# One block with delta-rule, RWKV, linear-recurrent and gated feed-forward sublayers

A Trainium2 kernel in Tile, and a series of changes to it. Each change is traced through the code, then its result is given.

The kernel runs a mixer made of four delta-rule groups and four RWKV groups, then a feed-forward, a linear-recurrent and a second feed-forward sublayer, on two halves of 512 tokens. In the mixer each group has three generators (inputs, first, second), and `together` interleaves the second part of one group, the first part of the next and the inputs of the one after. Most weights and activations go to the tensor engine as F32R high and low pairs, with three products for each k step summed in PSUM. Every tile belongs to a tag with a fixed number of buffers, and PSUM is divided into `mm=2, es=1, sa=3, sb=2`, eight banks in all. Semaphores come from the dependencies that the scheduler records, and a tile waits for a slot of its tag until all accesses to an earlier holder have finished.

## The inputs

The reference program's inputs, by name, type and shape:

~~~text
x: float32 [1, 1024, 1024]
c: float32 [1, 1024]
norm_pre: float32 [2, 2, 1024]
norm_post: float32 [2, 2, 1024]
ada_w: float32 [2, 2, 1024, 3072]
ada_b: float32 [2, 2, 3072]
ffn_w_gate: float32 [2, 1024, 2816]
ffn_w_up: float32 [2, 1024, 2816]
ffn_w_down: float32 [2, 2816, 1024]
mix_w_in: float32 [1, 1024, 3848]
mix_w_out: float32 [1, 1024, 1024]
gdn_conv_w: float32 [1, 4, 1536]
gdn_a_log: float32 [1, 4]
gdn_dt_bias: float32 [1, 4]
gdn_norm_w: float32 [1, 128]
rwkv_mu: float32 [1, 1792]
rwkv_w0: float32 [1, 512]
rwkv_w2: float32 [1, 64, 512]
rwkv_a0: float32 [1, 512]
rwkv_a2: float32 [1, 64, 512]
rwkv_g2: float32 [1, 128, 512]
rwkv_k_k: float32 [1, 512]
rwkv_k_a: float32 [1, 512]
rwkv_r_k: float32 [1, 8, 64]
rwkv_ln_w: float32 [1, 512]
rwkv_ln_b: float32 [1, 512]
lru_w_in: float32 [1, 1024, 2048]
lru_conv_w: float32 [1, 4, 1024]
lru_conv_b: float32 [1, 1024]
lru_wa: float32 [1, 4, 256, 256]
lru_ba: float32 [1, 1024]
lru_wx: float32 [1, 4, 256, 256]
lru_bx: float32 [1, 1024]
lru_lambda: float32 [1, 1024]
lru_w_out: float32 [1, 1024, 1024]
~~~

## The kernel

This version passes the check below. Parts that the changes do not touch are left out, as marked.

~~~python
import math
from contextlib import ExitStack
from itertools import chain
import numpy as np
import concourse.bass as bass
import concourse.tile as tile
from concourse import mybir
from concourse._compat import with_exitstack
F32 = mybir.dt.float32
F32R = mybir.dt.float32r
F16 = mybir.dt.float16
BF16 = mybir.dt.bfloat16
AF = mybir.ActivationFunctionType
ALU = mybir.AluOpType
PSUM = bass.MemoryType.PSUM
DRAM = bass.MemoryType.DRAM
T, D, DFF = 1024, 1024, 2816
TH = 512
KD = D // 128
NF = DFF // 128
NORM_EPS = 1e-6
GN_EPS = 64e-5
EXPM05 = math.exp(-0.5)
MIX0 = 14
COUNTS = ((33, 24, 13), (25, 28, 25))
F_BANKS = ("mm", "mm", "es", "sb", "sa", "sa", "sa", "sb")
M_BANKS = ("mm", "mm", "es", "sa", "mm", "mm", "es", "sa")
G_TAGS = ("p",) * 6 + ("s1",) * 4 + ("cy",) * 6 + ("ar",) * 2 + ("s2",) * 2 + ("e",) * 2
NC32 = 832
G_LEVELS = 7
R_LEVELS = 6
NC16 = 128 + 64 + G_LEVELS * 128 + R_LEVELS * 64 + 512
def make_constants():
    p = np.arange(128)[:, None]
    f = np.arange(128)[None, :]
    f64 = np.arange(64)[None, :]
    q = p % 64
    ident = (p == f)
    ones = np.ones((128, 128))
    blk = (p // 64 == f // 64)
    incl = (p <= f)
    below = (p > f)
    bk = np.concatenate([q < f64, q <= f64], 1)
    i64 = (q == f64)
    reset = np.broadcast_to(np.arange(512)[None, :] % 64 != 0, (128, 512))
    parts = [ident, ones, blk, incl, below, bk, i64]
    lev = [ident, i64]
    for n in range(G_LEVELS):
        s = 1 << n
        lev.append((p // (2 * s) == f // (2 * s)) & ((p // s) % 2 == 1) & ((f // s) % 2 == 0))
    for n in range(R_LEVELS):
        s = 1 << n
        lev.append((q // (2 * s) == f64 // (2 * s)) & ((f64 // s) % 2 == 1) & ((q // s) % 2 == 0))
    return np.concatenate([np.asarray(a, np.float32) for a in parts + lev + [reset]], 1)
class Block:
    def __init__(self, ctx, tc, a, out, dbg=None):
        self.ctx, self.tc, self.nc, self.a, self.out = ctx, tc, tc.nc, a, out
        self.dbg = dbg or {}
        self.n = 0
        self.run()
    def nm(self, s):
        self.n += 1
        return f"{s}_{self.n}"
    def pool(self, name, space=None):
        if space is None:
            return self.ctx.enter_context(self.tc.tile_pool(name=name, bufs=1))
        return self.ctx.enter_context(self.tc.tile_pool(name=name, bufs=1, space=space))
    def t(self, tag, shape, dt=F32, bufs=None):
        return self.pools[tag][0].tile(list(shape), dt, name=self.nm(tag), tag=tag, bufs=bufs or self.pools[tag][1])
    def tags(self, pool, **bufs):
        for k, b in bufs.items():
            self.pools[k] = (pool, b)
    def mm(self, out, lhsT, rhs, start=True, stop=True):
        self.nc.tensor.matmul(out, lhsT=lhsT, rhs=rhs, start=start, stop=stop)
    def tr(self, out, in_, n=128):
        self.nc.tensor.transpose(out, in_, self.ident[:n, :n])
    def act(self, out, in_, func, bias=0.0, scale=1.0, accum_out=None):
        if accum_out is not None:
            return self.nc.scalar.activation(out, in_, func, bias=bias, scale=scale, accum_out=accum_out)
        return self.nc.scalar.activation(out, in_, func, bias=bias, scale=scale)
    def split(self, full, tag, eng=None):
        hi, lo = self.pair(tag)
        self.nc.vector.tensor_copy(hi, full)
        (eng or self.nc.vector).tensor_tensor(lo, full, hi, ALU.subtract)
        return hi, lo
    def rsqrt(self, ps, scale, eps_col, tag="e"):
        n = ps.shape[-1]
        s = self.t(tag, [128, n])
        self.act(s, ps, AF.Identity, bias=eps_col, scale=scale)
        y = self.t(tag, [128, n])
        self.act(y, s, AF.Abs_reciprocal_sqrt)
        q = self.t(tag, [128, n])
        self.act(q, y, AF.Square)
        self.nc.vector.scalar_tensor_tensor(s, s, -0.5, q, ALU.mult, ALU.mult)
        self.nc.vector.scalar_tensor_tensor(q, s, 1.5, y, ALU.add, ALU.mult)
        return q
    def load_w(self, w, c0, nk=KD, n=128, tag=None):
# ... lines 98 to 100 left out
        for k0 in range(0, nk, step):
            m = min(step, nk - k0)
            wf = self.t("wf", [128, step, n])[:, :m]
            nc.sync.dma_start(wf, w[k0 * 128:(k0 + m) * 128, c0:c0 + n].rearrange("(k p) c -> p k c", p=128))
            wh = self.t(tag or "wh", [128, step, n], F32R)[:, :m]
            wl = self.t(tag or "wl", [128, step, n], F32R)[:, :m]
            nc.scalar.copy(wh, wf)
            (nc.gpsimd if self.pool_lo else nc.vector).tensor_tensor(wl, wf, wh, ALU.subtract)
            out += [(wh[:, k], wl[:, k]) for k in range(m)]
        return out
    def now(self, steps):
        while True:
            try:
                next(steps)
            except StopIteration as e:
                return e.value
    def together(self, tasks):
        done = [0] * len(tasks)
        left = list(range(len(tasks)))
        out = [None] * len(tasks)
        while left:
            j = min(left, key=lambda j: done[j] / tasks[j][1])
            try:
                next(tasks[j][0])
                done[j] += 1
            except StopIteration as e:
                out[j] = e.value
                left.remove(j)
        self.counts = done
        return out
    def gemm_fm(self, ps, w, xs):
        self.now(self.gemm_steps(ps, w, xs))
    def gemm_steps(self, ps, w, xs):
        nk = len(xs)
        for k in range(nk):
            (wh, wl), (xh, xl) = w[k], xs[k]
            self.mm(ps, wh, xh, start=(k == 0), stop=False)
            self.mm(ps, wh, xl, start=False, stop=False)
            self.mm(ps, wl, xh, start=False, stop=(k == nk - 1))
            yield
    def run(self):
        nc, a = self.nc, self.a
        self.pools = {}
        self.bg = iter(())
        self.pool_lo = False
        self.c = self.pool("const")
        main = self.pool("main")
        self.tags(main, wf=2, wh=3, wl=3, ht=16, yx=9, sm1=6, ss=8, e=8, jk=1)
        psum = self.pool("psum", PSUM)
        self.tags(psum, mm=2, es=1, sa=3, sb=2)
        x1, x2, x3, mT = [self.dram(n) for n in ("x1", "x2", "x3", "mT")]
        with ExitStack() as self.ctx:
            self.tags(self.pool("start"), a0=6, k0=12, k1=1)
            self.setup_columns()
            xs = self.normed(a["x"][0], 0, True)
            hs, AB = self.first_h(xs)
            self.setup_constants()
            self.mixer_params(a["mix_w_in"][0])
        with ExitStack() as self.ctx:
            self.tags(self.pool("work"), p=12, ar=2, s1=8, h16=6, cy=12, s2=4, ch=6, sg=2, gp=4, st=2, gb=2, ad=3, egc=3,
                      **{f"S{i}": 1 for i in range(8)})
            hs, AB, late = self.mixer(a["x"][0], x1, mT, hs, AB)
            self.layers(hs, AB, x1, x2, x3, late)
    def pair(self, tag):
        if tag == "ar":
            u = self.t(tag, [128, 2, 512], F32R)
            return u[:, 0], u[:, 1]
        return self.t(tag, [128, 512], F32R), self.t(tag, [128, 512], F32R)
    def tick(self, n=1):
        for _ in range(n):
            next(self.bg, None)
    def drain(self):
        for _ in self.bg:
            pass
    def dram(self, name):
        return self.ctx.enter_context(self.tc.tile_pool(name="d" + name, bufs=1, space=DRAM)).tile([T, D], F32, name=name)
    def setup_constants(self):
        nc, a, c = self.nc, self.a, self.c
        k16 = c.tile([128, NC16], F16, name="k16")
        for j in range(0, NC16, 512):
            n = min(512, NC16 - j)
            st = self.t("k0", [128, 512])
            nc.sync.dma_start(st[:, :n], a["consts"][:, NC32 + j:NC32 + j + n])
# ... lines 184 to 190 left out
    def setup_columns(self):
# ... lines 192 to 195 left out
        k32 = c.tile([128, 448], F32, name="k32")
        nc.sync.dma_start(k32[:, 0:128], a["consts"][:, 0:128])
        nc.sync.dma_start(k32[:, 128:448], a["consts"][:, 512:NC32])
        kr = c.tile([128, 384], F32R, name="kr")
# ... lines 200 to 207 left out
        sc = c.tile([128, 8], F32, name="sc")
# ... lines 209 to 237 left out
        cols = c.tile([128, 384], F32, name="cols")
# ... lines 239 to 245 left out
        dv = c.tile([128, 64], F32, name="dv")
# ... lines 247 to 276 left out
    def softplus(self, x, n):
        nc = self.nc
        y = self.t("sm1", [128, n])
        self.act(y, x, AF.Abs)
        self.act(y, y, AF.Exp, scale=-1.0)
        l = self.softplus_rest(y, n)
        nc.vector.scalar_tensor_tensor(l, x, 0.0, l, ALU.max, ALU.add)
        return l
    def first_h(self, xs):
        nc = self.nc
        ab = self.c.tile([128, 32], F32, name="ab00")
        A, B = ab[:, 16:24], ab[:, 0:8]
# ... lines 289 to 303 left out
        def rest(cb):
            acc, row = sums.pop(cb)
            self.ada_sum(ab, acc, cb, 0, 0, row)
# ... lines 307 to 316 left out
    def ada_add(self, acc, st, k):
        nc = self.nc
        if k == 0:
            nc.vector.tensor_scalar(acc, st, self.sc[:, 0:1], 0.0, ALU.mult, ALU.add)
        else:
            nc.vector.scalar_tensor_tensor(acc, st, self.sc[:, k:k + 1], acc, ALU.mult, ALU.add)
    def ada_sum(self, ab, acc, cb, l, s, row=None):
        nc = self.nc
        nb = self.adab(l, s)
        ps = self.t("es", [128, 512])
        for m in range(4):
            self.mm(ps[:, m:m + 1], acc[:, m * 128:(m + 1) * 128], self.ones[:, 0:1], stop=row is None)
            if row is not None:
                self.mm(ps[:, m:m + 1], row[0:1, m * 128:(m + 1) * 128], self.ones[0:1, 0:1], start=False)
        nc.vector.tensor_tensor(ab[:, cb * 4:cb * 4 + 4], ps[:, 0:4], nb[:, cb * 4:cb * 4 + 4], ALU.add)
        if cb in (2, 3):
            o = 4 * cb - 8
            nc.vector.scalar_tensor_tensor(ab[:, 16 + o:20 + o], ab[:, 8 + o:12 + o], 1.0, self.pre(l, s)[:, o:o + 4], ALU.add, ALU.mult)
    def ada_steps(self, l, s, tag, blocks, res, gtag):
        nc, a = self.nc, self.a
        w = a["ada_w"][l, s]
        if 0 in blocks:
            ab = self.c.tile([128, 32], F32, name=f"ab{l}{s}")
# ... lines 340 to 364 left out
    def load_x(self, x, t, tag="yx"):
        out = []
        for j in range(2):
            u = self.t(tag, [128, 512])
            self.nc.sync.dma_start(u, x[t * 128:(t + 1) * 128, j * 512:(j + 1) * 512])
            out.append(u)
        return out
    def rstd(self, ss):
        nc = self.nc
        r = self.t("sm1", [128, 1])
        nc.vector.tensor_tensor(r, ss[:, 0:1], ss[:, 1:2], ALU.add)
        nc.vector.tensor_scalar(r, r, 1.0 / D, NORM_EPS, ALU.mult, ALU.add)
        nc.gpsimd.tensor_tensor(r, r, self.mhalf[:, 0:1], ALU.pow)
        return r
    def square_sum(self, x, col):
        self.act(self.t("jk", [128, 512], BF16), x, AF.Square, accum_out=col)
    def normed(self, x, h, by_act=False):
        nc = self.nc
        xs = []
# ... lines 384 to 395 left out
        return xs
    def to_h(self, xs, A, B, ks=range(KD), banks=("mm",), spread=False):
        nc = self.nc
        hs = []
        for k in ks:
            ps = self.t(banks[k % len(banks)], [128, 512])
            for t in range(4):
                self.tr(ps[:, t * 128:(t + 1) * 128], xs[t][k // 4][:, (k % 4) * 128:(k % 4) * 128 + 128])
            full = self.t("e", [128, 512])
            self.act(full, ps, AF.Identity, bias=B[:, k:k + 1], scale=A[:, k:k + 1])
            hs.append(self.split(full, "ht", nc.gpsimd if spread and k % 2 else None))
        return hs
    def prenorm(self, x, h, A, B):
        return self.to_h(self.normed(x, h), A, B)
    def down(self, lhs, w, h, x_in, x_out, Gb, banks, xtag="yx", last=False):
        nc = self.nc
        nk = w.shape[0] // 128
# ... lines 413 to 415 left out
        def prod(ps, g, w, t, k):
            (gh, gl), (wh, wl) = g, w
            sl = slice(t * 128, (t + 1) * 128)
            self.mm(ps, gh[:, sl], wh, start=(k == 0), stop=False)
            self.mm(ps, gh[:, sl], wl, start=False, stop=False)
            self.mm(ps, gl[:, sl], wh, start=False, stop=(k == nk - 1))
        def scaled(t, half):
            self.square_sum(ps[t], ss[t][:, half:half + 1])
            y = self.t("yx", [128, 512])
            nc.vector.tensor_tensor(y, ps[t], Gb[half], ALU.mult)
            ys[t][half] = y
        def finish(t):
            r = self.rstd(ss[t])
            xt = xs[t] if xs else self.load_x(x_in, 4 * h + t)
            for j in range(2):
                nc.vector.scalar_tensor_tensor(xt[j], ys[t][j], r, xt[j], ALU.mult, ALU.add)
                nc.sync.dma_start(x_out[(4 * h + t) * 128:(4 * h + t + 1) * 128, j * 512:(j + 1) * 512], xt[j])
# ... lines 433 to 470 left out
    def lru(self, h, hs):
# ... lines 472 to 475 left out
        E = lambda: self.t("e", [128, 512])
        if h == 0:
# ... lines 478 to 480 left out
            self.cp = self.c.tile([128, 32], F32, name="cp")
# ... lines 482 to 485 left out
            self.carry = self.c.tile([128, 8], F32, name="carry")
        def branch(b):
            out = []
            for m in (2 * b, 2 * b + 1):
                ps = self.now(self.proj(w, 1024 + 128 * m, hs))
                cv = self.with_tail(ps, m, h)
                y = self.conv(ps, cv, lambda j: col["lru_conv_w"][:, 8 * j + m:8 * j + m + 1], col["lru_conv_b"][:, m:m + 1], "cy")
                out.append((y, self.split(y, "s1")))
            return out
        ys = []
        nxt = branch(0)
        for b in range(4):
# ... lines 498 to 518 left out
            for i, m in enumerate(ms):
                stt(xb[i], gs[i], 1.0, xb[i], ALU.add, ALU.mult)
                self.act(gs[i], rs[i], AF.Exp, scale=self.cp[:, m:m + 1], bias=self.cp[:, m:m + 1])
                self.act(rs[i], rs[i], AF.Tanh, scale=self.cp[:, 8 + m:9 + m], bias=self.cp[:, 8 + m:9 + m])
            for r, g in zip(rs, gs):
                stt(r, g, 1.0, r, ALU.add, ALU.mult)
                stt(g, r, 2.0, r, ALU.add, ALU.mult)
                self.act(g, g, AF.Sqrt, scale=-1.0)
            for i, m in enumerate(ms):
                r, g = rs[i], gs[i]
                stt(xb[i], xb[i], 0.5, g, ALU.mult, ALU.mult)
                ts(r, r, 1.0, 0.0, ALU.add, ALU.add)
                nc.vector.tensor_tensor_scan(g, r, xb[i], 0.0 if h == 0 else self.carry[:, m:m + 1], ALU.mult, ALU.add)
                if h == 0:
                    nc.vector.tensor_copy(self.carry[:, m:m + 1], g[:, 511:512])
                stt(g, g, 0.5, zs[i], ALU.mult, ALU.mult)
                ys.append(self.split(g, "p" if m < 6 else "ar"))
        return ys, a["lru_w_out"][0]
    def layers(self, hs, AB, x1, x2, x3, late):
        out = self.out[0]
        subs = [(lambda h, hs: self.ffn(0, h, hs), x1, x2), (self.lru, x2, x3), (lambda h, hs: self.ffn(1, h, hs), x3, out)]
        ids = [(0, 1), (1, 0), (1, 1)]
        res = [dict() for _ in subs]
        for n, (body, x_in, x_out) in enumerate(subs):
            if n == 0:
                self.bg = chain(self.ada_steps(0, 1, "ad", (4, 5), res[0], "st"), self.ada_steps(1, 0, "ad", range(6), res[1], "gb"))
            else:
                self.bg = self.ada_steps(*ids[n + 1], "ad", range(6), res[n + 1], "st") if n + 1 < len(subs) else iter(())
            for h in range(2):
                self.pool_lo = n == 1
                gs, wd = body(h, hs)
                self.pool_lo = False
                if h == 0:
                    late()
                    hs = self.prenorm(x_in, 1, *AB)
                elif n + 1 < len(subs):
                    self.drain()
                    AB = res[n + 1]["A"], res[n + 1]["B"]
                    hs = self.prenorm(x_out, 0, *AB)
                self.down(lambda k: gs[k], wd, h, x_in, x_out, res[n]["G"], F_BANKS if n or h else F_BANKS[4:] + F_BANKS[:4],
                          "p", n + 1 == len(subs) and h == 1)
                late = lambda: None
    def mixer(self, x, x_out, mT, hs, AB):
        nc, a, c = self.nc, self.a, self.c
        w = a["mix_w_in"][0]
        self.tails = c.tile([128, 26, 3], F32, name="tails")
        r0, r1 = {}, {}
        self.bg = chain(self.ada_steps(0, 0, "ad", (4, 5), r0, "gb"), self.ada_steps(0, 1, "ad", range(4), r1, None))
        self.S = {}
        self.pool_lo = True
        groups = [(h, i) for h in range(2) for i in (0, 4, 1, 5, 2, 6, 3, 7)]
        one, two = {}, {}
        half = {}
        def inputs(n, hs):
            h, i = groups[n]
            if i == 0:
                if h:
                    hs = self.prenorm(x, h, *AB)
                self.hs = hs
                half["sc"] = self.gdn_scalars(hs)
                yield
            if i < 4:
                return (yield from self.gdn(w, hs, half["sc"], i, h))
            if i == 4:
                half["lora"] = yield from self.rwkv_lora(w, hs, h)
            return (yield from self.rwkv(w, hs, *half["lora"], i - 4, h))
        def second(n, steps):
            h, i = groups[n]
            o = yield from steps
            nc.sync.dma_start(mT[i * 128:(i + 1) * 128, h * 512:(h + 1) * 512], o)
            if "o" in self.dbg:
                nc.sync.dma_start(self.dbg["o"][i * 128:(i + 1) * 128, h * 512:(h + 1) * 512], o)
        self.hs = hs
        for n in range(len(groups) + 2):
            if n == len(groups):
                hs = self.prenorm(x_out, 0, *AB)
            if n == MIX0:
                self.drain()
                self.mix_out(0, x, x_out, mT, r0["G"], M_BANKS)
                AB = r1["A"], r1["B"]
            tasks, kinds = [], []
            if n >= 2:
                kind = groups[n - 2][1] >= 4
                tasks.append((second(n - 2, two.pop(n - 2)()), COUNTS[kind][2]))
                kinds.append(2)
            if 1 <= n <= len(groups):
                kind = groups[n - 1][1] >= 4
                tasks.append((one.pop(n - 1)(), COUNTS[kind][1]))
                kinds.append(1)
            if n < len(groups):
                kind = groups[n][1] >= 4
                tasks.append((inputs(n, self.hs), COUNTS[kind][0]))
                kinds.append(0)
            for kind, res in zip(kinds, self.together(tasks)):
                if kind == 1:
                    two[n - 1] = res
                elif kind == 0:
                    one[n] = res
            if "counts" in self.dbg:
                print(n, kinds, self.counts)
        self.pool_lo = False
        return hs, AB, lambda: self.mix_out(1, x, x_out, mT, r0["G"], F_BANKS)
    def mix_out(self, h, x, x_out, mT, Gb, banks):
        nc = self.nc
        def lhs(k):
            u = self.t("e", [128, 512])
            nc.sync.dma_start(u, mT[k * 128:(k + 1) * 128, h * 512:(h + 1) * 512])
            return self.split(u, "p" if h == 0 else "ht")
        self.down(lhs, self.a["mix_w_out"][0], h, x, x_out, Gb, banks)
    def mixer_params(self, w):
        nc, a, c = self.nc, self.a, self.c
        g2 = c.tile([128, 512], F32, name="g2")
        nc.sync.dma_start(g2, a["rwkv_g2"][0])
        w2a2 = c.tile([128, 512], F32, name="w2a2")
        nc.sync.dma_start(w2a2[0:64], a["rwkv_w2"][0])
        nc.sync.dma_start(w2a2[64:128], a["rwkv_a2"][0])
        wab = c.tile([128, KD, 8], F32, name="wab")
        nc.sync.dma_start(wab, w[:, 2048:2056].rearrange("(k p) c -> p k c", p=128))
        wabr = c.tile([128, 2, KD, 8], F32R, name="wabr")
        nc.vector.tensor_copy(wabr[:, 0], wab)
        nc.vector.tensor_tensor(wabr[:, 1], wab, wabr[:, 0], ALU.subtract)
        hd = c.tile([128, 16], F32, name="hd")
        nc.sync.dma_start(hd[:, 0:4], a["gdn_a_log"][0].partition_broadcast(128))
        nc.sync.dma_start(hd[:, 4:8], a["gdn_dt_bias"][0].partition_broadcast(128))
        self.act(hd[:, 8:12], hd[:, 0:4], AF.Exp)
        self.g2, self.w2a2, self.wabr, self.hd = g2, w2a2, wabr, hd
    def with_tail(self, ps, idx, h):
        nc = self.nc
        cv = self.t("e", [128, 515])
        if h == 0:
            nc.vector.memset(cv[:, 0:3], 0.0)
        else:
            nc.vector.tensor_copy(cv[:, 0:3], self.tails[:, idx, :])
        self.act(cv[:, 3:515], ps, AF.Copy)
        if h == 0:
            nc.vector.tensor_copy(self.tails[:, idx, :], cv[:, 512:515])
        return cv
    def proj(self, w, c0, hs):
        ps = self.t("mm", [128, 512])
        yield from self.gemm_steps(ps, self.load_w(w, c0), hs)
        self.tick()
        return ps
    def conv(self, ps, cv, wcol, bias=0.0, tag="e"):
        nc = self.nc
        y = self.t(tag, [128, 512])
        self.act(y, ps, AF.Identity, scale=wcol(3), bias=bias)
        for j in range(3):
            nc.vector.scalar_tensor_tensor(y, cv[:, j:j + 512], wcol(j), y, ALU.mult, ALU.add)
        return y
    def head_sum(self, x, mat, scale=1.0, tag="e", bank="es", more=None):
        q = self.t(tag, [128, 512])
        self.act(q, x, AF.Square, scale=scale)
        if more is not None:
            self.nc.gpsimd.tensor_tensor(q, q, more, ALU.add)
        ps = self.t(bank, [128, 512])
        self.mm(ps, mat, q)
        return ps
    def gdn_scalars(self, hs):
        nc = self.nc
        ps = self.t("mm", [128, 512])
        wh, wl = self.wabr[:, 0], self.wabr[:, 1]
        for k in range(KD):
            self.mm(ps[0:8], wh[:, k], hs[k][0], start=(k == 0), stop=False)
            self.mm(ps[0:8], wh[:, k], hs[k][1], start=False, stop=False)
            self.mm(ps[0:8], wl[:, k], hs[k][0], start=False, stop=(k == KD - 1))
        ab = self.t("e", [128, 512])
        nc.vector.tensor_copy(ab[0:8], ps[0:8])
        pt = self.t("es", [128, 512])
        for t in range(4):
            self.tr(pt[:, t * 8:t * 8 + 8], ab[0:8, t * 128:(t + 1) * 128], 8)
        o = self.t("sg", [128, 8, 16])
        x = o[:, 0, :]
        v = lambda r: r.rearrange("p (t h) -> p t h", h=4)
        pv = pt[:, 0:32].rearrange("p (t c) -> p t c", c=8)
        bc = lambda r: r.unsqueeze(1).to_broadcast([128, 4, 4])
        nc.vector.tensor_tensor(v(x), pv[:, :, 0:4], bc(self.hd[:, 4:8]), ALU.add)
        self.act(v(o[:, 1, :]), pv[:, :, 4:8], AF.Tanh, scale=0.5)
        sp = self.softplus(x, 16)
        nc.vector.scalar_tensor_tensor(v(x), v(sp), -1.0, bc(self.hd[:, 8:12]), ALU.mult, ALU.mult)
        nc.vector.tensor_scalar(o[:, 1, :], o[:, 1, :], 0.5, 0.5, ALU.mult, ALU.add)
        pg = self.t("es", [128, 512])
        self.mm(pg[:, 0:16], self.incl, x)
        self.mm(pg[:, 16:32], self.below, x)
        self.mm(pg[:, 32:48], self.ones, x)
        self.act(o[:, 2:5, :].rearrange("p a b -> p (a b)"), pg[:, 0:48], AF.Exp)
        nc.vector.scalar_tensor_tensor(o[:, 5, :], o[:, 1, :], -1.0, o[:, 2, :], ALU.mult, ALU.mult)
        nc.vector.tensor_scalar(o[:, 6, :], o[:, 1, :], 0.5, 0.0, ALU.mult, ALU.add)
        self.gp = [self.t("gp", [128, 16], F32R) for _ in range(2)]
        nc.vector.tensor_copy(self.gp[0], x)
        nc.vector.tensor_tensor(self.gp[1], x, self.gp[0], ALU.subtract)
        return o
    def gdn(self, w, hs, sc, i, h):
        q = yield from self.gdn_inputs(w, hs, i, h)
        gp = self.gp
        def first():
            c = yield from self.gdn_first(q, sc, gp, i)
            return lambda: self.gdn_second(q, sc, c, i, h)
        return first
    def gdn_inputs(self, w, hs, i, h):
# ... lines 718 to 741 left out
        nc.vector.scalar_tensor_tensor(o, th, 1.0, z, ALU.add, ALU.mult)
        out.append(o)
        return out
    def inverse(self, im, lev, nlev, first, one16, one32, prod, shape, tags):
        nc = self.nc
        pv = lambda ps: ps.rearrange("p (c n) -> p c n", n=shape[2])
        X = Z = None
        for n in range(nlev):
            lv = self.t("h16", shape, F16)
            nc.gpsimd.tensor_tensor(lv, first, lev[n].unsqueeze(1).to_broadcast(shape), ALU.mult)
            last = n == nlev - 1
            pw = self.t("sa", [128, 512])
            if n == 0:
                prod(pw, lv, None)
                yield
                X = self.t("h16", shape, F16)
                nc.vector.tensor_tensor(X, one16, pv(pw), ALU.subtract)
                Z = self.t("h16", shape, F16)
# ... lines 760 to 763 left out
            Y = self.t("h16", shape, F16)
            nc.vector.tensor_tensor(Y, one16, pv(pw), ALU.subtract)
            px = self.t("sa", [128, 512])
            prod(px, Z, Y)
            pz = self.t("sa", [128, 512])
            prod(pz, Y, Z)
            yield
            X = self.t(tags[0] if last else "h16", shape, F32 if last else F16)
            Z = self.t(tags[1] if last else "h16", shape, F32 if last else F16)
            nc.scalar.copy(X, pv(px))
            nc.vector.tensor_copy(Z, pv(pz))
        pr = self.t("sa", [128, 512])
        prod(pr, im, X)
        yield
        R = self.t("s1", shape)
        nc.vector.tensor_tensor(R, one32, pv(pr), ALU.subtract)
        return X, Z, R
    def gdn_first(self, q, sc, gp, i):
        nc = self.nc
        qT, kT, vT, zT = q
        S4 = [128, 4, 128]
        tl = lambda x, t: x[:, t * 128:(t + 1) * 128]
        fl = lambda x: x.rearrange("p t n -> p (t n)")
        pv = lambda ps: ps.rearrange("p (t n) -> p t n", n=128)
        bc = lambda x: x.unsqueeze(1).to_broadcast(S4)
        s = lambda row, t: sc[:, row, 4 * t + i:4 * t + i + 1]
        bank = lambda: self.t("sa", [128, 512])
        gm = self.t("s1", S4)
        for t in range(4):
            nc.vector.tensor_scalar(gm[:, t], self.below, s(0, t), 0.0, ALU.mult, ALU.add)
        pe = bank()
        self.mm(pe, self.incl, fl(gm))
        yield
        e = self.t("s1", S4)
        self.act(e, pv(pe), AF.Exp)
        nc.vector.tensor_tensor(e, e, bc(self.below), ALU.mult)
        pp = bank()
        for t in range(4):
            self.mm(tl(pp, t), tl(kT, t), tl(kT, t))
        yield
        for t in range(4):
            nc.vector.scalar_tensor_tensor(e[:, t], tl(pp, t), s(1, t), e[:, t], ALU.mult, ALU.mult)
        im = self.t("s1", S4)
        nc.gpsimd.tensor_tensor(im, e, bc(self.ident), ALU.add)
        def prod(ps, x, y):
            for t in range(4):
                self.mm(tl(ps, t), x[:, t], self.id16 if y is None else y[:, t])
        Z, X, R = yield from self.inverse(im, self.glev, G_LEVELS, e, bc(self.id16), bc(self.ident), prod, S4, ("cy", "s1"))
        pz = bank()
        prod(pz, X, R)
        yield
        nc.vector.tensor_tensor(Z, Z, pv(pz), ALU.add)
        pet = bank()
        for t in range(4):
            self.mm(tl(pet, t), gm[:, t], self.incl)
        yield
        et = self.t("cy", S4)
        self.act(et, pv(pet), AF.Exp)
        nc.vector.tensor_tensor(et, et, bc(self.incl), ALU.mult)
        pb = bank()
        for t in range(4):
            for j in range(2):
                self.mm(tl(pb, t), gp[j][:, 4 * t + i:4 * t + i + 1].to_broadcast([128, 128]), self.inclr, start=(j == 0), stop=(j == 1))
        yield
        qe = self.t("cy", S4)
        self.act(qe, pv(pb), AF.Exp)
        nc.vector.tensor_tensor(qe, qe, pv(qT), ALU.mult)
        pq = bank()
        for t in range(4):
            self.mm(tl(pq, t), tl(kT, t), tl(qT, t))
        yield
        nc.vector.tensor_tensor(et, pv(pq), et, ALU.mult)
        pk = bank()
        for t in range(4):
            self.tr(tl(pk, t), tl(kT, t))
        yield
        kd = self.t("cy", S4)
        for t in range(4):
            self.act(kd[:, t], tl(pk, t), AF.Copy, scale=s(3, t))
        pvv = bank()
        for t in range(4):
            self.tr(tl(pvv, t), tl(vT, t))
        yield
        bv = self.t("cy", S4)
        for t in range(4):
            self.act(bv[:, t], tl(pvv, t), AF.Copy, scale=s(6, t))
        return Z, et, qe, kd, bv
    def gdn_second(self, q, sc, carry, i, h):
        nc = self.nc
        qT, kT, vT, zT = q
        Z, et, qe, kd, bv = carry
        tl = lambda x, t: x[:, t * 128:(t + 1) * 128]
        s = lambda row, t: sc[:, row, 4 * t + i:4 * t + i + 1]
        o = self.t("s2", [128, 512])
        if h == 0:
            S = self.t(f"S{i}", [128, 128])
            nc.vector.memset(S, 0.0)
            self.S[i] = S
        for t in range(4):
            S = self.S[i]
            pc = self.t("sb", [128, 512])
            self.mm(pc[:, 0:128], tl(kT, t), S)
            yield
            rhs = self.t("ch", [128, 128])
            nc.vector.scalar_tensor_tensor(rhs, pc[:, 0:128], s(5, t), bv[:, t], ALU.mult, ALU.add)
            self.mm(pc[:, 128:256], Z[:, t], rhs)
            yield
            vn = self.t("ch", [128, 128])
            nc.vector.tensor_copy(vn, pc[:, 128:256])
            po = self.t("sb", [128, 512])
            self.mm(po[:, 0:128], kd[:, t], vn)
            self.mm(po[:, 128:256], S, qe[:, t], stop=False)
            self.mm(po[:, 128:256], vn, et[:, t], start=False)
            nc.vector.scalar_tensor_tensor(S, S, s(4, t), po[:, 0:128], ALU.mult, ALU.add)
            self.act(tl(o, t), po[:, 128:256], AF.Copy)
            yield
        qq = self.t("s2", [128, 512])
        self.act(qq, qT, AF.Square, scale=128 * NORM_EPS ** 0.5)
        ss = self.head_sum(o, self.ones, 1.0, "s2", "sb", qq)
        r = self.rsqrt(ss, 1.0 / 128, self.eps[512 * NORM_EPS ** 2], "s2")
        nc.vector.tensor_tensor(o, o, r, ALU.mult)
        nc.vector.tensor_tensor(o, o, zT, ALU.mult)
        return o
    def shifted(self, ps, idx, j, h, tag):
        nc = self.nc
        cv = self.with_tail(ps, idx, h)
        y = self.t(tag, [128, 512])
        self.act(y, ps, AF.Identity, scale=self.omu[:, j:j + 1])
        nc.vector.scalar_tensor_tensor(y, cv[:, 2:514], self.col["rwkv_mu"][:, j:j + 1], y, ALU.mult, ALU.add)
        return y
    def rwkv_lora(self, w, hs, h):
        nc = self.nc
        wdad = self.shifted((yield from self.proj(w, 2056 + 1536, hs)), 24, 12, h, "st")
        self.act(wdad[0:64], wdad[0:64], AF.Tanh)
        sgd = self.shifted((yield from self.proj(w, 2056 + 1664, hs)), 25, 13, h, "st")
        self.act(sgd, sgd, AF.Tanh, scale=0.5)
        nc.vector.tensor_scalar(sgd, sgd, 0.5, 0.5, ALU.mult, ALU.add)
        return sgd, wdad
    def rwkv_inputs(self, w, hs, sgd, wdad, p, h):
        nc = self.nc
        tt, stt, ts = nc.vector.tensor_tensor, nc.vector.scalar_tensor_tensor, nc.vector.tensor_scalar
        cl = lambda c: c[:, p:p + 1]
        sl = slice(p * 128, (p + 1) * 128)
        c8 = lambda x: x.rearrange("p (c n) -> p c n", n=64)
        E = lambda: self.t("e", [128, 512])
# ... lines 909 to 917 left out
        G = E()
# ... lines 919 to 922 left out
        self.act(G, G, AF.Exp, scale=-1.0)
        egc = self.t("egc", [128, 8])
        nc.vector.tensor_copy(egc, eg[:, :, 64])
        k = self.shifted((yield from self.proj(w, 2056 + 512 + 128 * p, hs)), 12 + 4 + p, 4 + p, h, "e")
        ss = self.head_sum(k, self.blk, cl(self.col["rwkv_k_k"]))
        rn = self.rsqrt(ss, 1.0, self.eps[NORM_EPS])
# ... lines 929 to 948 left out
        return ar, bt, kt, v, bo, egc
    def rwkv(self, w, hs, sgd, wdad, p, h):
        q = yield from self.rwkv_inputs(w, hs, sgd, wdad, p, h)
        def first():
            c = yield from self.rwkv_first(q)
            return lambda: self.rwkv_second(q, c, sgd, p, h)
        return first
    def rwkv_first(self, q):
# ... lines 957 to 963 left out
        def each(ps, f, g, n=64):
            for c in range(8):
                for j in hh:
                    self.mm(ps[j, c * n:c * n + n], f(j, c), g(j, c))
# ... lines 968 to 980 left out
        def turned(x, tag):
            ps = bank()
            each(ps, lambda j, c: x[j, c * 64:c * 64 + 64], lambda j, c: self.ident[j, j])
            yield
            y = self.t(tag, S8)
            nc.scalar.copy(y, c8(ps))
            return y
# ... lines 988 to 990 left out
        def prod(ps, x, y):
            each(ps, lambda j, c: x[j, c], (lambda j, c: self.i64h[j]) if y is None else (lambda j, c: y[j, c]))
        X, Z, R = yield from self.inverse(im, self.rlev, R_LEVELS, ab, bc(self.i64h), bc(self.i64), prod, S8, ("s1", "cy"))
# ... lines 994 to 996 left out
        nc.vector.tensor_tensor(Z, Z, c8(pz), ALU.add)
        vtk = yield from turned(v, "s1")
        ktk = yield from turned(kt, "s1")
        ak, akq = yield from masked(kt, ("s1", "s1"))
        pu = bank()
        each(pu, lambda j, c: ak[j, c], lambda j, c: vtk[j, c])
        yield
        u = self.t("cy", S8)
        nc.scalar.copy(u, c8(pu))
        py = bank()
        each(py, lambda j, c: vtk[j, c], lambda j, c: akq[j, c])
        yield
        yv = self.t("cy", S8)
        nc.scalar.copy(yv, c8(py))
        pk = bank()
        each(pk, lambda j, c: ktk[j, c], lambda j, c: vtk[j, c])
        yield
        kv = self.t("cy", S8)
        nc.vector.tensor_tensor(kv, c8(pk), egc.unsqueeze(2).to_broadcast(S8), ALU.mult)
        btk = yield from turned(bt, "cy")
        return Z, abq, btk, u, yv, kv
    def rwkv_second(self, q, carry, sgd, p, h):
        nc = self.nc
        ar, bt, kt, v, bo, egc = q
        Z, abq, btk, u, yv, kv = carry
        stt = nc.vector.scalar_tensor_tensor
        hh = [slice(0, 64), slice(64, 128)]
        yT = self.t("s2", [128, 512])
        key = 4 + p
        if h == 0:
            S = self.t(f"S{key}", [128, 64])
            nc.vector.memset(S, 0.0)
            self.S[key] = S
        for c in range(8):
            S = self.S[key]
            cs = slice(c * 64, c * 64 + 64)
            pc = self.t("sb", [128, 512])
            for j in hh:
                self.mm(pc[j, 0:64], ar[j, c, 0], S[j])
            yield
            se = self.t("ch", [128, 64])
            stt(se, S, egc[:, c:c + 1], kv[:, c], ALU.mult, ALU.add)
            rhs = self.t("ch", [128, 64])
            nc.vector.tensor_tensor(rhs, pc[:, 0:64], u[:, c], ALU.add)
            for j in hh:
                self.mm(pc[j, 64:128], Z[j, c], rhs[j])
            yield
            sa = self.t("ch", [128, 64])
            nc.vector.tensor_scalar(sa, pc[:, 64:128], -1.0, 0.0, ALU.mult, ALU.add)
            po = self.t("sb", [128, 512])
            for j in hh:
                self.mm(po[j, 0:64], btk[j, c], sa[j])
            for j in hh:
                self.mm(po[j, 64:128], S[j], ar[j, c, 1], stop=False)
            for j in hh:
                self.mm(po[j, 64:128], sa[j], abq[j, c], start=False)
            stt(S, po[:, 0:64], egc[:, c:c + 1], se, ALU.mult, ALU.add)
            self.act(yT[:, cs], po[:, 64:128], AF.Copy)
            yield
        nc.vector.tensor_tensor(yT, yT, yv.rearrange("p c n -> p (c n)"), ALU.add)
        pm = self.t("sb", [128, 512])
        self.mm(pm, self.blk, yT)
        stt(yT, pm, -1.0 / 64, yT, ALU.mult, ALU.add)
        ss = self.head_sum(yT, self.blk, 1.0, "s2", "sb")
        rs = self.rsqrt(ss, 1.0 / 64, self.eps[GN_EPS], "s2")
        nc.vector.tensor_tensor(yT, yT, rs, ALU.mult)
        cl = lambda n: self.col[n][:, p:p + 1]
        nc.vector.tensor_scalar(yT, yT, cl("rwkv_ln_w"), cl("rwkv_ln_b"), ALU.mult, ALU.add)
        nc.vector.tensor_tensor(yT, yT, bo, ALU.add)
        pg = self.t("sb", [128, 512])
        self.mm(pg, self.g2[:, p * 128:(p + 1) * 128], sgd)
        nc.vector.tensor_tensor(yT, pg, yT, ALU.mult)
        return yT
INS = ["x", "c", "norm_pre", "norm_post", "ada_w", "ada_b", "ffn_w_gate", "ffn_w_up", "ffn_w_down",
       "mix_w_in", "mix_w_out", "gdn_conv_w", "gdn_a_log", "gdn_dt_bias", "gdn_norm_w",
# ... lines 1072 to 1074 left out
@with_exitstack
def block_kernel(ctx, tc, ins, out, dbg=None):
    Block(ctx, tc, ins, out, dbg)
_INS = INS
_OUTS = [((1, T, D), "float32")]
def kernel(**inputs):
    import concourse.bacc as bacc
    from concourse.bass_utils import run_bass_kernel_spmd
    nc = bacc.Bacc("TRN2", target_bir_lowering=False, num_devices=1)
    arrays, aps = {}, {}
    for name in INS + ["consts"]:
        arr = np.ascontiguousarray(make_constants() if name == "consts" else inputs[name])
        arrays[f"in_{name}_dram"] = arr
        aps[name] = nc.dram_tensor(f"in_{name}_dram", arr.shape, mybir.dt.from_np(arr.dtype), kind="ExternalInput").ap()
    out = nc.dram_tensor("out_0_dram", (1, T, D), F32, kind="ExternalOutput").ap()
# ... lines 1090 to 1094 left out
~~~

## The check

Each version is built for the chip and then run in the instruction-level simulator with its race detector on. The run must end, and the outputs must be finite and agree with the reference within bounds. A version can fail by a data race (a PSUM bank conflict among them), a semaphore race, a deadlock, NaN or inf, wrong values, a read of memory that it has not written, or a refusal by the build. The simulator fills memory that was never written with NaN and refuses most reads of bytes that still belong to an earlier tile. Tile gives a tile its slot at its first write; tiles of one tag take their slots in the order in which the code first writes them, while other ready work may be reordered; a deadlock over slots is found when the kernel is built.

## Change 1, to the kernel above

~~~diff
--- before.py
+++ after.py
@@ -870,12 +870,11 @@
             yield
             vn = self.t("ch", [128, 128])
             nc.vector.tensor_copy(vn, pc[:, 128:256])
-            po = self.t("sb", [128, 512])
-            self.mm(po[:, 0:128], kd[:, t], vn)
-            self.mm(po[:, 128:256], S, qe[:, t], stop=False)
-            self.mm(po[:, 128:256], vn, et[:, t], start=False)
-            nc.vector.scalar_tensor_tensor(S, S, s(4, t), po[:, 0:128], ALU.mult, ALU.add)
-            self.act(tl(o, t), po[:, 128:256], AF.Copy)
+            self.mm(pc[:, 256:384], kd[:, t], vn)
+            self.mm(pc[:, 384:512], S, qe[:, t], stop=False)
+            self.mm(pc[:, 384:512], vn, et[:, t], start=False)
+            nc.vector.scalar_tensor_tensor(S, S, s(4, t), pc[:, 256:384], ALU.mult, ALU.add)
+            self.act(tl(o, t), pc[:, 384:512], AF.Copy)
             yield
         qq = self.t("s2", [128, 512])
         self.act(qq, qT, AF.Square, scale=128 * NORM_EPS ** 0.5)
~~~

In gdn_second the change drops the tile po and writes its two products into columns 256:384 and 384:512 of pc. Two things are to be checked: whether no matmul with start=True falls in the bank of pc between the two matmuls that accumulate in pc[:, 384:512], and whether pc[:, 128:256] keeps its values until vn has been copied from it.

The matmuls into `pc` come in this order: columns 0:128, 128:256, 256:384, then 384:512 with `stop=False`, then 384:512 with `start=False`. `pc` is [128, 512] in F32, which is one 2 KiB bank, so each start=True matmul clears the accumulate bits of the whole bank. The last one to do so opens 384:512 itself. No `yield` stands between it and the closing matmul, other tasks write other tiles, and the scheduler keeps accesses to one bank of a tile in code order. The closing product finds its bits set and adds.

The Trainium skill's page "PSUM — Partial Sum Buffer" states that such a clear touches the bits and not the data. `nc.vector.tensor_copy(vn, pc[:, 128:256])` also precedes the matmul into 256:384, which takes `vn` as an operand. The four column ranges are disjoint, so nothing overwrites 128:256.

`S` is read by the matmul into 384:512 before `scalar_tensor_tensor` writes it. Each step now takes one "sb" tile of two, and its readers wait for no later "sb" tile.

Verdict: it passes the check.

Result: the version passed the check.

## Change 2, to the kernel above

~~~diff
--- before.py
+++ after.py
@@ -788,15 +788,17 @@
         bc = lambda x: x.unsqueeze(1).to_broadcast(S4)
         s = lambda row, t: sc[:, row, 4 * t + i:4 * t + i + 1]
         bank = lambda: self.t("sa", [128, 512])
+        wide = lambda row: sc[:, row, i:16:4].unsqueeze(2).to_broadcast(S4)
         gm = self.t("s1", S4)
-        for t in range(4):
-            nc.vector.tensor_scalar(gm[:, t], self.below, s(0, t), 0.0, ALU.mult, ALU.add)
+        nc.vector.tensor_tensor(gm, bc(self.below), wide(0), ALU.mult)
+        bb = self.t("s1", S4)
+        nc.vector.tensor_tensor(bb, bc(self.below), wide(1), ALU.mult)
         pe = bank()
         self.mm(pe, self.incl, fl(gm))
         yield
         e = self.t("s1", S4)
         self.act(e, pv(pe), AF.Exp)
-        nc.vector.tensor_tensor(e, e, bc(self.below), ALU.mult)
+        nc.vector.tensor_tensor(e, e, bb, ALU.mult)
         pp = bank()
         for t in range(4):
             self.mm(tl(pp, t), tl(kT, t), tl(kT, t))
~~~

In gdn_first the change builds gm with one broadcast multiply, adds an "s1" tile bb holding below times row 1 of sc, and multiplies e by bb instead of below. Two things are to be checked: whether the "s1" buffers can hold bb beside the other tiles live in that tag, and whether e carries the factor s(1, t) exactly once when im is formed.

`s1=8` is set in `self.tags`. `gm`, `bb` and `e` are written in this order, and the only reader of `bb` is `nc.vector.tensor_tensor(e, e, bb, ALU.mult)`, which comes before `im`. Later `gdn_first` holds at most `gm`, `e`, `im` and two "s1" tiles from `inverse`, which is five. `together` has one first part at a time, so `bb` finds room. The slice `i:16:4` picks columns 4 * t + i, the same ones as `s`, so `gm` is unchanged.

`bb[:, t]` holds `below` times `s(1, t)`, so after the multiply `e` already has that factor. The loop below is untouched: `nc.vector.scalar_tensor_tensor(e[:, t], tl(pp, t), s(1, t), e[:, t], ALU.mult, ALU.mult)` multiplies by `s(1, t)` again. `im` is `e` plus `self.ident`, so its entries below the diagonal carry the square.

Row 1 of `sc` is 0.5 * tanh + 0.5, between 0 and 1; at 0.5 these entries are halved. `inverse` solves and refines against this matrix, and `Z` sets `vn`, `S` and `o`. Everything is finite, and the values are wrong.

Verdict: it gives wrong values.

Result: the version gave wrong values.

~~~text
output 0 (1, 1024, 1024): relative error 4.582e-02 (under 2e-2 is asked for); farthest at (0, 574, 114): 5.960668563842773 for 7.048040390014648
~~~

## Change 3, on top of change 1

~~~diff
--- before.py
+++ after.py
@@ -1042,15 +1042,14 @@
             yield
             sa = self.t("ch", [128, 64])
             nc.vector.tensor_scalar(sa, pc[:, 64:128], -1.0, 0.0, ALU.mult, ALU.add)
-            po = self.t("sb", [128, 512])
             for j in hh:
-                self.mm(po[j, 0:64], btk[j, c], sa[j])
+                self.mm(pc[j, 128:192], btk[j, c], sa[j])
             for j in hh:
-                self.mm(po[j, 64:128], S[j], ar[j, c, 1], stop=False)
+                self.mm(pc[j, 192:256], S[j], ar[j, c, 1], stop=False)
             for j in hh:
-                self.mm(po[j, 64:128], sa[j], abq[j, c], start=False)
-            stt(S, po[:, 0:64], egc[:, c:c + 1], se, ALU.mult, ALU.add)
-            self.act(yT[:, cs], po[:, 64:128], AF.Copy)
+                self.mm(pc[j, 192:256], sa[j], abq[j, c], start=False)
+            stt(S, pc[:, 128:192], egc[:, c:c + 1], se, ALU.mult, ALU.add)
+            self.act(yT[:, cs], pc[:, 192:256], AF.Copy)
             yield
         nc.vector.tensor_tensor(yT, yT, yv.rearrange("p c n -> p (c n)"), ALU.add)
         pm = self.t("sb", [128, 512])
~~~

In rwkv_second the change drops the tile po and puts its two products in columns 128:192 and 192:256 of pc. Two things are to be checked: whether the start=True matmul of one half j leaves the other half's open sum in pc[j, 192:256] intact, and whether every read of the old S comes before stt writes the new S.

`hh` is `slice(0, 64)` and `slice(64, 128)`, so the first half writes quadrants 0 and 1 of the bank and the second half quadrants 2 and 3. The Trainium skill's page "PSUM — Partial Sum Buffer" states that a first matmul clears bits over the whole bank, but only in the quadrants it writes. For the first half, only the second half's opening matmul stands between the opening and closing matmuls of 192:256, and it clears quadrants 2 and 3. For the second half, only the first half's `start=False` matmul stands between, and it clears nothing. The start=True matmuls into 128:192 come before both openings, and the scheduler keeps accesses to one bank of a tile in code order. Both sums stay intact.

The old `S` is read by the matmul into `pc[j, 0:64]`, by `stt(se, S, ...)` and by the matmul into `pc[j, 192:256]`. All three are emitted before `stt(S, pc[:, 128:192], egc[:, c:c + 1], se, ...)`, and the scheduler holds that write until they have finished. It takes the old state through `se`.

The four blocks use 256 of 512 columns, and `sa` has copied 64:128 before either new block uses `sa`.

Verdict: it passes the check.

Result: the version passed the check.

## Change 4, on top of change 3

~~~diff
--- before.py
+++ after.py
@@ -23,6 +23,8 @@
 EXPM05 = math.exp(-0.5)
 MIX0 = 14
 COUNTS = ((33, 24, 13), (25, 28, 25))
+PARTS = ((0, 1), (1, 1), (2, 1))
+PRE = 0
 F_BANKS = ("mm", "mm", "es", "sb", "sa", "sa", "sa", "sb")
 M_BANKS = ("mm", "mm", "es", "sa", "mm", "mm", "es", "sa")
 G_TAGS = ("p",) * 6 + ("s1",) * 4 + ("cy",) * 6 + ("ar",) * 2 + ("s2",) * 2 + ("e",) * 2
@@ -114,20 +116,13 @@
                 next(steps)
             except StopIteration as e:
                 return e.value
-    def together(self, tasks):
-        done = [0] * len(tasks)
-        left = list(range(len(tasks)))
-        out = [None] * len(tasks)
-        while left:
-            j = min(left, key=lambda j: done[j] / tasks[j][1])
+    def part(self, kind, steps):
+        while True:
             try:
-                next(tasks[j][0])
-                done[j] += 1
+                next(steps)
             except StopIteration as e:
-                out[j] = e.value
-                left.remove(j)
-        self.counts = done
-        return out
+                return e.value
+            yield kind
     def gemm_fm(self, ps, w, xs):
         self.now(self.gemm_steps(ps, w, xs))
     def gemm_steps(self, ps, w, xs):
@@ -567,55 +562,49 @@
         self.S = {}
         self.pool_lo = True
         groups = [(h, i) for h in range(2) for i in (0, 4, 1, 5, 2, 6, 3, 7)]
-        one, two = {}, {}
         half = {}
-        def inputs(n, hs):
+        state = {}
+        def unit(n):
             h, i = groups[n]
             if i == 0:
-                if h:
-                    hs = self.prenorm(x, h, *AB)
-                self.hs = hs
-                half["sc"] = self.gdn_scalars(hs)
-                yield
+                self.hs = self.prenorm(x, h, *AB) if h else hs
+                half["sc"] = self.gdn_scalars(self.hs)
+                yield 0
             if i < 4:
-                return (yield from self.gdn(w, hs, half["sc"], i, h))
-            if i == 4:
-                half["lora"] = yield from self.rwkv_lora(w, hs, h)
-            return (yield from self.rwkv(w, hs, *half["lora"], i - 4, h))
-        def second(n, steps):
-            h, i = groups[n]
-            o = yield from steps
+                steps = self.gdn(w, self.hs, half["sc"], i, h)
+            else:
+                if i == 4:
+                    half["lora"] = yield from self.part(0, self.rwkv_lora(w, self.hs, h))
+                steps = self.rwkv(w, self.hs, *half["lora"], i - 4, h)
+            first = yield from self.part(0, steps)
+            second = yield from self.part(1, first())
+            o = yield from self.part(2, second())
             nc.sync.dma_start(mT[i * 128:(i + 1) * 128, h * 512:(h + 1) * 512], o)
-            if "o" in self.dbg:
-                nc.sync.dma_start(self.dbg["o"][i * 128:(i + 1) * 128, h * 512:(h + 1) * 512], o)
-        self.hs = hs
-        for n in range(len(groups) + 2):
-            if n == len(groups):
-                hs = self.prenorm(x_out, 0, *AB)
-            if n == MIX0:
+        units = [unit(n) for n in range(len(groups))]
+        at = [(float(n), 0, 0) for n in range(len(groups))]
+        left = set(range(len(groups)))
+        mixed = False
+        while left:
+            n = min((n for n in left if at[n][1] or not any(m in left and not at[m][1] for m in range(n))), key=lambda n: (at[n][0], n))
+            tau, kind, count = at[n]
+            if not mixed and tau >= MIX0:
+                mixed = True
                 self.drain()
                 self.mix_out(0, x, x_out, mT, r0["G"], M_BANKS)
-                AB = r1["A"], r1["B"]
-            tasks, kinds = [], []
-            if n >= 2:
-                kind = groups[n - 2][1] >= 4
-                tasks.append((second(n - 2, two.pop(n - 2)()), COUNTS[kind][2]))
-                kinds.append(2)
-            if 1 <= n <= len(groups):
-                kind = groups[n - 1][1] >= 4
-                tasks.append((one.pop(n - 1)(), COUNTS[kind][1]))
-                kinds.append(1)
-            if n < len(groups):
-                kind = groups[n][1] >= 4
-                tasks.append((inputs(n, self.hs), COUNTS[kind][0]))
-                kinds.append(0)
-            for kind, res in zip(kinds, self.together(tasks)):
-                if kind == 1:
-                    two[n - 1] = res
-                elif kind == 0:
-                    one[n] = res
-            if "counts" in self.dbg:
-                print(n, kinds, self.counts)
+                out_AB = r1["A"], r1["B"]
+                out_hs = None
+            if mixed and out_hs is None and tau >= len(groups) + PRE and all(at[m][1] for m in left):
+                out_hs = self.prenorm(x_out, 0, *out_AB)
+            try:
+                k = next(units[n])
+            except StopIteration:
+                left.remove(n)
+                continue
+            count = count + 1 if k == kind else 0
+            gdn = groups[n][1] < 4
+            begin, span = PARTS[k]
+            at[n] = (n + begin + span * count / COUNTS[not gdn][k], k, count)
+        hs, AB = out_hs, out_AB
         self.pool_lo = False
         return hs, AB, lambda: self.mix_out(1, x, x_out, mT, r0["G"], F_BANKS)
     def mix_out(self, h, x, x_out, mT, Gb, banks):
~~~

The change replaces together with one generator per group, advanced by the position in at, and calls prenorm on x_out once every remaining unit is past part 0. Two things are to be checked: whether every read of self.hs is emitted before that prenorm takes "ht" tiles, and whether the parts that at interleaves keep each tag's live tiles within its buffers.

`self.hs` feeds `gdn_scalars`, `rwkv_lora`, `gdn` and `rwkv`, and its reads end before the part 0 generator returns. `at[n][1]` leaves 0 only after a yield of kind 1, so `all(at[m][1] for m in left)` means that every such read has been emitted. The eight pairs of the prenorm take the 16 "ht" slots, and each slot waits only for readers earlier in the code. Unit 15 enters part 1 at position 16, so the call is reached.

"s2" has four slots, and the end of a second part fills them: `o` or `yT`, then `s`, `y` and `q` of `rsqrt`. Part 2 of unit n yields 12 or 24 times, so its last position is n + 2 + 11/13 or n + 2 + 23/25, below n + 3. Unit n + 1 can emit one segment of its part 2 before that, which writes one "sb" tile and no "s2" tile. `o` or `yT` is first written in its third segment, past n + 3, when unit n has left. The other "sb" slot serves `pm`, `ss` and `pg` in turn.

Apart from a first segment that comes early, at most one unit is in each part, as in one `together` call, and `mix_out(0, ...)` still comes when units 12 and 13 are in flight and unit 14 has not started.

Verdict: it passes the check.

Result: the version passed the check.

## Change 5, to the kernel above

~~~diff
--- before.py
+++ after.py
@@ -1043,15 +1043,14 @@
             yield
             sa = self.t("ch", [128, 64])
             nc.vector.tensor_scalar(sa, pc[:, 64:128], -1.0, 0.0, ALU.mult, ALU.add)
-            po = self.t("sb", [128, 512])
             for j in hh:
-                self.mm(po[j, 0:64], btk[j, c], sa[j])
+                self.mm(pc[j, 128:192], btk[j, c], sa[j])
             for j in hh:
-                self.mm(po[j, 64:128], S[j], ar[j, c, 1], stop=False)
+                self.mm(pc[j, 192:256], S[j], ar[j, c, 1], stop=False)
             for j in hh:
-                self.mm(po[j, 64:128], sa[j], abq[j, c], start=False)
-            stt(S, po[:, 0:64], egc[:, c:c + 1], se, ALU.mult, ALU.add)
-            self.act(yT[:, cs], po[:, 64:128], AF.Copy)
+                self.mm(pc[j, 192:256], sa[j], abq[j, c], start=False)
+            stt(S, pc[:, 128:192], egc[:, c:c + 1], se, ALU.mult, ALU.add)
+            self.act(yT[:, cs], pc[:, 192:256], AF.Copy)
             yield
         nc.vector.tensor_tensor(yT, yT, yv.rearrange("p c n -> p (c n)"), ALU.add)
         pm = self.t("sb", [128, 512])
~~~

In rwkv_second alone the change drops the tile po and writes its products into columns 128:256 of pc, while gdn_second keeps its own po. Two things are to be checked: whether the "sb" buffers still free in the order in which gdn_second and rwkv_second write them, and whether each half's sum in pc[j, 192:256] accumulates undisturbed by other start=True matmuls in that bank.

`together` gets at most one task of kind 2, and the next call starts after it has returned, so all "sb" tiles of one second part are written before those of the next. In `gdn_second`, `pc` frees after the copy to `vn`, and `po` after the update of `S` and the copy to `o`; none of these waits for a later "sb" tile. In `rwkv_second` each of the eight chunks now takes one tile, whose last readers are `stt(S, pc[:, 128:192], ...)` and `self.act(yT[:, cs], pc[:, 192:256], AF.Copy)`. With `sb=2` the slots free in the order of writing, and `pm`, `ss` and `pg` follow, each with its own reader.

Half 0 writes partitions 0 to 63 and half 1 partitions 64 to 127. By the Trainium skill's page "PSUM — Partial Sum Buffer", a first matmul clears bits only in the 32-partition quadrants that it writes. Between the opening and closing matmuls of `pc[j, 192:256]` in one half, no start=True matmul writes that half's quadrants; those into 0:64, 64:128 and 128:192 are all earlier, and the scheduler keeps accesses to one bank of a tile in code order. The closing product adds to the opening one in both halves.

Verdict: it passes the check.

Result: the version passed the check.
